# A change to a kernel

A Trainium2 kernel in raw Bass. Each change is traced through the code before it is run; then its result is given, and at the end why.

## The inputs

From the reference program:

~~~python
D_MODEL = 1024
BATCH = 1
SEQ = 256
DEPTH = 2
EPS = 1e-6
HEAD_DIM = 64
Q_BLOCK = 128
LRU_WIDTH = 512
LRU_BLOCKS = 8
LRU_BLOCK = LRU_WIDTH // LRU_BLOCKS
CONV_WIDTH = 4
LRU_C = 8.0
NSA_HEADS = 8
NSA_KV_GROUPS = 2
NSA_HPG = NSA_HEADS // NSA_KV_GROUPS
CMP_LEN = 32
CMP_STRIDE = 16
CMP_HIDDEN = 128
SLC_LEN = 64
SLC_TOPN = 8
WIN = 512
FORCE_SCORE = 1e4
DSA_HEADS = 16
DSA_KV_HEADS = 2
DSA_HPG = DSA_HEADS // DSA_KV_HEADS
IDX_HEADS = 8
IDX_DIM = 64
IDX_TOPK_MAX = 256
D_FF = -(-8 * D_MODEL // (3 * 256)) * 256
NSA_Q = NSA_HEADS * HEAD_DIM
NSA_KV = NSA_KV_GROUPS * HEAD_DIM
IN0_SIZES = (LRU_WIDTH, LRU_WIDTH, NSA_Q, NSA_KV, NSA_KV, NSA_KV, NSA_KV, NSA_KV, NSA_KV, NSA_HEADS * 3)
IN0 = sum(IN0_SIZES)
MIX0 = LRU_WIDTH + NSA_Q
IN1_SIZES = (DSA_HEADS * HEAD_DIM, DSA_KV_HEADS * HEAD_DIM, DSA_KV_HEADS * HEAD_DIM, IDX_HEADS * IDX_DIM, IDX_DIM, IDX_HEADS)
IN1 = sum(IN1_SIZES)
MIX1 = DSA_HEADS * HEAD_DIM
CTX_LEN = 256
GRID_W = 64
SGU_HEADS = 4
def setup_inputs(seed=0):
    out = dict(first_inputs(seed))
    for name, value in second_inputs(seed + 1).items():
        if name != "x":
            out[name + "_2"] = value
    return out
def setup_inputs(seed=0):
    import zlib
    import numpy as np
    out = dict(_drawn_inputs(seed))
    spreads = {}
    factors = {'l0_norm_mix': 3.662,
     'l0_norm_ffn': 3.116,
     'l0_mod_b': 3.351,
     'l0_conv_b': 5.316,
     'l0_lru_ba': 8.0,
     'l0_lru_bx': 8.0,
     'l0_cmp_pe_k': 6.521,
     'l0_cmp_w1_k': 2.673,
     'l1_norm_mix': 3.104,
     'l1_norm_ffn': 3.239,
     'l1_mod_b': 3.961,
     'ctx_2': 3.563,
     'b_ada_2': 4.067,
     'sgu_norm_2': 8.0,
     'b_sgu_2': 8.0,
     'q_lora_norm_2': 8.0,
     'kv_lora_norm_2': 8.0,
     'q_norm_2': 8.0,
     'k_norm_2': 8.0}
    for name, (base, spread) in spreads.items():
        noise = np.random.default_rng([zlib.crc32(name.encode()), seed]).standard_normal(out[name].shape)
        drawn = base * np.exp(spread * noise) if base else spread * noise
        out[name] = __import__('jax').numpy.asarray(drawn.astype(out[name].dtype))
    for name, factor in factors.items():
        out[name] = (out[name] * factor).astype(out[name].dtype)
    return out
~~~

## The kernel

This version passes the check below. Parts that the changes do not touch are left out, as marked.

~~~python
from collections import namedtuple
from contextlib import ExitStack
import numpy as np
import concourse.bass as bass
from concourse import mybir
F32 = mybir.dt.float32
ACT = mybir.ActivationFunctionType
ALU = mybir.AluOpType
X = mybir.AxisListType.X
P = 128
D = 1024
DC = D // P
T = 256
NT = T // P
# ... lines 15 to 17 left out
HD = 64
TAKEN = -3e38
NEG = -1e30
# ... lines 21 to 27 left out
NE, CAP, DE = 16, 2 * T // 16, 512
GE = P // CAP
NG = NE // GE
# ... lines 31 to 36 left out
C_CMP = C_DFTD + 256
C_CAUSAL = C_CMP + NT * 256
C_IDENT = C_CAUSAL + P
C_IOTA = C_IDENT + P
C_ROPE = C_IOTA + CAP
C_END = C_ROPE + 2 * T + P
# ... lines 43 to 74 left out
    for i, (_, matrix, s) in enumerate(ada_beside_ffn(layer)):
# ... lines 76 to 95 left out
    for layer in range(2):
# ... lines 97 to 105 left out
def program(nc, A):
    ctx = ExitStack()
    with ctx:
# ... lines 109 to 113 left out
        xT_ = sb("xT", DC * T)
        cT_ = sb("ctxT", DC * T)
        hT_ = sb("hT", DC * T)
        tab = sb("tab", C_ROPE - C_CAUSAL)
        ones = sb("ones", P)
# ... lines 119 to 127 left out
        banks = [ctx.enter_context(nc.psum_tensor(f"bank{i}", [P, 512], F32)) for i in range(8)]
# ... lines 129 to 131 left out
        xT, cT, hT = v3(xT_, 0, DC, T), v3(cT_, 0, DC, T), v3(hT_, 0, DC, T)
# ... lines 133 to 148 left out
        def mod(matrix, seg, c, n=1, cond=0):
            if matrix < 2:
                o = MODO[matrix] + seg * 8 + c
                return mods[:, o:o + n]
            o = MODO[matrix] + (seg * 8 + c) * 2 + cond
            return mods[:, o:o + 2 * n - 1:2] if n > 1 else mods[:, o:o + 1]
# ... lines 155 to 165 left out
        slot_of, before, landed, count = [], [], [], [0] * max(MOE_SLOTS)
# ... lines 167 to 188 left out
        out_copied, stored = sem("out_copied"), sem("stored")
        pe_to_dve, dve_read = sem("pe_to_dve"), sem("dve_read")
# ... lines 191 to 209 left out
        gathered, xs_ready = sem("gathered"), sem("xs_ready")
        gu_done, hid_silu, hid_ready = sem("gu_done"), sem("hid_silu"), sem("hid_ready")
        hid_turned, hid_copied, y_ready, y_read = sem("hid_turned"), sem("hid_copied"), sem("y_ready"), sem("y_read")
        weights_ready, weights_turned = sem("weights_ready"), sem("weights_turned")
        spread_done, spread_added = sem("spread_done"), sem("spread_added")
# ... lines 215 to 217 left out
            def take(self, *shape):
                n = 1
                for s in shape:
                    n *= s
                ap = scr[:, self.at:self.at + n]
                self.at += n
                assert self.at <= SCR, self.at
                if len(shape) == 2:
                    ap = ap.rearrange("p (a b) -> p a b", a=shape[0])
                elif len(shape) == 3:
                    ap = ap.rearrange("p (a b c) -> p a b c", a=shape[0], b=shape[1])
                return ap
        xn = v3(scr, 0, DC, T)
        std = scr[:, 2048:2304]
        tok_in = v3(scr, 4096, NT, D)
# ... lines 233 to 280 left out
        ada_slots = [af.take(DC, 512) for _ in range(ADA_SLOTS)]
# ... lines 282 to 311 left out
        MoeBuffers = namedtuple("MoeBuffers", "mxn mhT hidT pgw pgT pm xtok xs ys rows mstd end")
        def moe_buffers_two():
# ... lines 314 to 316 left out
            hidT = [am.take(4, P) for _ in range(2)]
            pgw = [am.take(NT, P) for _ in range(2)]
            pgT = [am.take(T) for _ in range(2)]
            pm = [am.take(NT, NE * CAP) for _ in range(2)]
            xtok = [am.take(NT, D), v3(hT_, 0, NT, D)]
            ax = Arena(0)
            xs = [ax.take(DC, P) for _ in range(2)]
            ys = [ax.take(D) for _ in range(2)]
            assert ax.at <= rows_at
            return MoeBuffers(mxn, mhT, hidT, pgw, pgT, pm, xtok, xs, ys,
                              [scr[0:NE, rows_at + i * T:rows_at + (i + 1) * T] for i in range(4)],
                              scr[:, rows_at + 4 * T:rows_at + 5 * T], am.at)
        def moe_buffers_one():
            am = Arena(0)
            hidT, pgw, pgT, pm = am.take(4, P), am.take(NT, P), am.take(T), am.take(NT, NE * CAP)
            assert am.at <= DC * T
            return MoeBuffers(cT, cT, [None, hidT], [None, pgw], [None, pgT], [None, pm],
# ... lines 334 to 337 left out
        for layer in range(2):
# ... lines 339 to 347 left out
        def source(key):
# ... lines 349 to 351 left out
            if kind == "ada":
                m, s = key[1:]
                w = A[f"l{m}_mod_w"] if m < 2 else A["w_ada_2"][m - 2]
                return cols(w, s * 512, 512)
            if kind == "in0":
                return cols(A["l0_w_in"], *in0_cols[key[1]])
            if kind == "in1":
                return cols(A["l1_w_in"], *in1_cols[key[1]])
            if kind == "in2":
                return cols(A["w_in_2"][key[1]], *in2_cols[key[2]])
            if kind == "lru":
                out = []
                for i, n in enumerate(("l0_lru_wa", "l0_lru_wx")):
                    out.append(((0, P), (i * 256, 256), A[n].rearrange("(a two) i j -> (two i) a j", two=2)))
                for i, n in enumerate(("l0_cmp_w2_k", "l0_cmp_w2_v")):
                    out.append(((0, P), (512 + i * HD, HD), A[n]))
                return out
            if kind == "cmp":
                return [((0, P), (i * 2048, 2048), A[n].rearrange("(c p) n -> p c n", p=P))
                        for i, n in enumerate(("l0_cmp_w1_k", "l0_cmp_w1_v"))]
            if kind == "out":
                layer, half = key[1:]
                w = A[f"l{layer}_w_out"]
                if layer == 0 and half == 0:
                    return [((0, P), (0, 4096), w[0:512, :].rearrange("(c p) n -> p c n", p=P))]
                out = []
                for g in range(2):
                    o = 512 + g * 256 if layer == 0 else g * 512 + half * 256
# ... lines 380 to 382 left out
            if kind == "wg" or kind == "wu":
                n = min(512, F - key[2] * 512)
                return cols(A[f"l{key[1]}_ffn_{kind}"], key[2] * 512, n)
            if kind == "wd":
                n = min(512, F - key[2] * 512)
                w = A[f"l{key[1]}_ffn_wd"][key[2] * 512:key[2] * 512 + n, :]
                return [((0, P), (0, n // P * D), w.rearrange("(c p) n -> p c n", p=P))]
            if kind == "mla":
                l = key[1]
                return [((0, P), (3072, C_END - C_ROPE), A["shape_tables"][:, C_ROPE:C_END]),
                        ((0, P), (0, 1536), A["w_uq_2"][l].rearrange("(c p) n -> p c n", p=P)),
                        ((0, P), (1536, 1024), A["w_ukv_2"][l]),
                        ((0, P), (2560, 512), A["w_sgu_2"][l].rearrange("h p q -> p h q"))]
            if kind == "tab":
                return [((0, P), (0, C_CAUSAL), A["shape_tables"][:, 0:C_CAUSAL])]
            if kind == "moe":
                return [((0, P), (0, SLOT), moe_source(*key[1:]))]
            if kind == "out2":
# ... lines 401 to 410 stand in the diff
            if len(a.shape) == 3:
                return a.rearrange("l h p -> (l h) p")
            if len(a.shape) == 2:
                return a.rearrange("a (r p) -> (a r) p", p=P)
            return a.rearrange("(r p) -> r p", p=P)
        @block.sync
        def _(sp):
            sp.dma_start(tab[:, :], A["shape_tables"][:, C_CAUSAL:C_ROPE]).then_inc(tab_loaded, 16)
            sp.dma_start(tok_in[:, :, :], A["x"][0].rearrange("(t p) d -> p t d", p=P)).then_inc(x_loaded, 16)
            def load_small():
                o = 0
                for n in VEC_NAMES[2]:
                    sp.dma_start(vec_rows[o:o + VEC_ROWS[n], 2, :], vector_rows(n)).then_inc(loads, 16)
                    o += VEC_ROWS[n]
                for n, (a, first, m) in HEAD_VECS.items():
                    o = vcol[n] - 2 * P
                    for copy in range(P // m):
                        sp.dma_start(vec_rows[o:o + 2, 2, copy * m:(copy + 1) * m], A[a][:, first:first + m])\
                            .then_inc(loads, 16)
                for i, n in enumerate(("l0_cmp_pe_k", "l0_cmp_pe_v")):
                    for j in range(2):
                        sp.dma_start(pe_rows[:, i * P + j * HD:i * P + j * HD + HD], A[n]).then_inc(loads, 16)
                sp.dma_start(cmp_mask, A["shape_tables"][:, C_CMP:C_CMP + NT * 256].rearrange(
                    "p (t n) -> p t n", t=NT)).then_inc(loads, 16)
            def load_rows(layer):
                sp.dma_start(sgu_gain, A["sgu_norm_2"][layer:layer + 1, :].to_broadcast([P, 256]))\
                    .then_inc(row_loads, 16)
                for h in range(MH):
                    lo = h % 2 * HD
                    sp.dma_start(sgu_bias[lo:lo + HD, h // 2, :],
                                 A["b_sgu_2"][layer, h:h + 1, :].to_broadcast([HD, P])).then_inc(row_loads, 16)
# ... lines 442 to 450 left out
            def load_ada(layer, first, end):
                pieces_ = ada_beside_ffn(layer)
                before = len(ada_ops[0]) if layer else 0
                for i in range(first, min(end, len(pieces_))):
                    if i == 0:
                        sp.wait_ge(slots_released, index[("out", layer, 0)][0] + 1)
                    if i >= ADA_SLOTS:
                        sp.wait_ge(ada_product_done,
# ... lines 459 to 461 left out
                    (_, _, src), = source(pieces_[i])
                    sp.dma_start(ada_slots[at % ADA_SLOTS], src).then_inc(ada_slot_loaded[at % ADA_SLOTS], 16)
            k = 0
            while k < len(pieces):
                key = pieces[k]
                if before[k] >= 0:
                    sp.wait_ge(slots_released, before[k] + 1)
                for (p0, p1), (o, n), src in source(key):
# ... lines 470 to 472 left out
                    sp.dma_start(dst, src).then_inc(slot_loaded[slot_of[k]], 16)
# ... lines 474 to 478 left out
                if key == ("in1", 1):
                    sp.wait_ge(acc_ready, 16)
                    sp.wait_ge(ada_product_done, len(ada_ops[0]))
                    sp.dma_start(tok_in2[:, :, :], A["ctx_2"][0].rearrange("(t p) d -> p t d", p=P))\
                        .then_inc(ctx_loaded, 16)
                if key == ("mla", 0) \
                        and ("mla", 0) not in pieces[:k - 1]:
                    sp.wait_ge(ada_cols, ada_total)
                    for l in range(2):
                        sp.dma_start(v3(wrt, l * P, DC, NE),
                                     A["w_router_2"][l].rearrange("(c p) n -> p c n", p=P))\
                            .then_inc(row_loads, 16)
                    load_rows(0)
# ... lines 492 to 500 stand in the diff
        CHUNKS = (0, 2, 4, 6, 1, 3, 5, 7)
        eps, zero = small[:, 119:120], small[:, 98:99]
        std_written, gelu_written, gates_written = [], [], []
        def nsa_units():
            return [(qt, c) for qt in (1, 0) for c in range(4)]
        def dsa_units():
            return [(0, 0), (1, 0), (1, 1), (0, 1), (1, 2), (0, 2), (1, 3), (0, 3)]
        def mla_units():
            return [(qt, c) for qt in range(NT) for c in range(MH // 2)]
        negs = small[:, 232:240].rearrange("p (u g s) -> p u g s", u=2, g=2)
        sums = small[:, 240:248].rearrange("p (u g s) -> p u g s", u=2, g=2)
        inverses = small[:, 248:256].rearrange("p (u g s) -> p u g s", u=2, g=2)
        @block.tensor
        def _(pe):
            n = {"dve": 0, "act": 0, "columns_read": 0, "jobs_read": 0, "piece": 0, "phase": 0, "ln": 0, "unit": 0, "ada": 0, "gu": 0,
                 "squares": 0, "x": 0, "h": 0, "fresh": False, "turned": 0, "from_act": 0, "from_dve": 0, "moe_bank": 0, "xs": 0,
                 "weights": 0, "spread": 0}
            ada_log = []
            owed = []
            def mm(out, lhsT, rhs, start=True, stop=True, signal=None):
                ins = nc.tensor.matmul(out, lhsT, rhs, start=start, stop=stop, skip_group_check=True)
                if signal is not None:
                    ins.then_inc(signal, 1)
                elif owed:
                    owed.pop(0)
                    ins.then_inc(slots_released, 1)
                return ins
            def turn(out, in_, signal=None):
                k = in_.shape[0]
                ins = nc.tensor.transpose(out, in_, ident[0:k, 0:k])
                if signal is not None:
                    ins.then_inc(signal, 1)
                return ins
            def barrier():
                n["phase"] += 1
                pe.drain().then_inc(pe_phase, 1)
# ... lines 537 to 559 left out
            def stay_busy(count):
# ... lines 561 to 563 left out
                for _ in range(count):
                    nc.tensor.matmul(b[:, 0:T], ones[:, :], tab[:, 0:T], start=True, stop=True, skip_group_check=True)
            def use(key):
                k = n["piece"]
                assert pieces[k] == key, (pieces[k], key)
                n["piece"] += 1
                pe.wait_ge(slot_loaded[slot_of[k]], landed[k])
                return slot(k)
            def release():
                owed.append(1)
            def settle():
                while owed:
                    owed.pop(0)
                    pe.drain().then_inc(slots_released, 1)
            def sum_squares(b, sq, i):
                n["squares"] += 1
                pe.wait_ge(squares_ready, n["squares"])
                mm(b[:, 0:T], ones[:, :], sq[:, CHUNKS[i], :], start=(i == 0), stop=(i == DC - 1),
# ... lines 582 to 1011 left out
            def mixers(layer, stream):
# ... lines 1013 to 1118 left out
                for c in range(2):
                    for t in range(NT):
                        for g in range(2):
                            h = 2 * c + g
                            mm(b[g * HD:(g + 1) * HD, c * T + t * P:c * T + (t + 1) * P],
                               vg[:, t, h * HD:(h + 1) * HD], wsT[:, h * P:(h + 1) * P],
                               signal=pe_to_dve if c and t and g else None)
                if stream:
                    b = bank_for_dve()
                    mm(b[:, :], swap, qraw.rearrange("p c t -> p (c t)"), signal=pe_to_dve)
                from_dve()
                for c in range(2):
                    b = bank_for_dve()
                    for s in range(2):
                        mm(b[:, 0:T], dftd[:, s, :], acs[:, s, c, :], start=(s == 0), stop=(s == 1),
                           signal=pe_to_dve if s else None)
# ... lines 1135 to 1161 left out
            def route(layer, stream):
# ... lines 1163 to 1167 left out
                for t in range(NT):
                    to_tok(b[:, t * NE:(t + 1) * NE], wr, 0, NE, t, h=mhT, signal=pe_to_dve if t else None)
                def turn_tokens(t):
                    for half in range(2):
                        b = bank_for_act()
                        for c in range(4):
                            turn(b[:, c * P:(c + 1) * P], mhT[:, half * 4 + c, t * P:(t + 1) * P],
# ... lines 1175 to 1178 left out
                for t in range(NT):
                    turn(b[0:NE, t * P:(t + 1) * P], aff[stream][:, t, :], pe_to_dve if t else None)
# ... lines 1181 to 1184 left out
                for t in range(NT):
                    turn(b[:, t * NE:(t + 1) * NE], exs[2][:, t * P:(t + 1) * P],
                         pe_to_dve if t else None)
                n["from_dve"] += 1
                n["from_act"] += 1
            def experts(layer, streams):
                m = moe_buffers[layer]
                hidT, pgw, pgT, pm, xtok, xs, ys = m.hidT, m.pgw, m.pgT, m.pm, m.xtok, m.xs, m.ys
                ns = len(streams)
                groups = NG * layer
                halves_ = 2 * NG * layer
# ... lines 1196 to 1203 left out
                def gather(g):
                    for s in streams:
                        for half in range(2):
                            n["xs"] += 1
                            b = next_bank(xs_ready, n["xs"])
                            for c in range(4):
                                cols = slice(256 * (2 * half + c // 2) + c % 2, 256 * (2 * half + c // 2 + 1), 2)
# ... lines 1211 to 1214 left out
                def turn_weights(g):
                    for i, s in enumerate(streams):
                        n["xs"] += 1
                        b = next_bank(xs_ready, n["xs"])
                        pe.wait_ge(weights_ready, halves_ + g * ns + i + 1)
                        for t in range(NT):
                            turn(b[:, t * P:(t + 1) * P], pgw[s][:, t, :], weights_turned if t else None)
                    n["weights"] = n["xs"]
                def spread(g):
                    pe.wait_ge(y_read, groups + g + 1)
                    pe.wait_ge(xs_ready, n["weights"])
                    for s in streams:
                        for j in range(4):
                            n["spread"] += 1
                            b = next_bank(spread_added, n["spread"])
                            for i in range(2):
                                c = 2 * j + i
                                mm(b[:, i * T:(i + 1) * T], ys[s][:, c * P:(c + 1) * P], pgT[s],
                                   signal=spread_done if i else None)
# ... lines 1234 to 1236 left out
                for g in range(NG):
                    pe.wait_ge(xs_ready, n["xs"])
                    for kind in range(2):
                        for s4 in range(4):
                            w = use(("moe", layer, kind, g, s4)).rearrange("p (e s n) -> p e s n", e=GE, s=2)
                            for c2 in range(2):
                                c = 2 * s4 + c2
                                for i, s in enumerate(streams):
                                    for j in range(GE):
                                        last = c2 == 1 and i == ns - 1 and j == GE - 1
# ... lines 1247 to 1249 left out
                        if kind == 0:
                            if g:
                                spread(g - 1)
                            turn_weights(g)
                    pe.drain().then_inc(gu_done, 1)
                    if g < NG - 1:
                        gather(g + 1)
                    for i, s in enumerate(streams):
                        pe.wait_ge(hid_ready, halves_ + g * ns + i + 1)
                        for f in range(4):
                            turn(banks[2 * s][:, f * P:(f + 1) * P], hid[s][:, f * P:(f + 1) * P],
                                 hid_turned if f == 3 else None)
                    for b in range(4, 8):
# ... lines 1263 to 1268 stand in the diff
                            if f == 0:
                                pe.wait_ge(hid_copied, halves_ + g * ns + i + 1)
                            for half in range(2):
                                for j in range(GE):
                                    last = half == 1 and i == ns - 1 and j == GE - 1
                                    mm(banks[4 + 2 * s + half][32 * j:32 * j + 32, :],
                                       hidT[s][:, f, 32 * j:32 * j + 32],
                                       w[:, j, half * 512:(half + 1) * 512], start=(f == 0), stop=(f == 3),
# ... lines 1277 to 1294 stand in the diff
                 "x": 0, "xn": 0, "ada": 0, "from_pe": 0, "moe_bank": 0, "gathered": 0, "weights": 0}
            def barrier():
                n["phase"] += 1
                act.drain().then_inc(act_phase, 1)
                act.wait_ge(pe_phase, n["phase"])
                act.wait_ge(dve_phase, n["phase"])
            def link(ins):
                n["chain"] += 1
                ins.then_inc(act_chain, 1)
                act.wait_ge(act_chain, n["chain"])
            def job():
                k = n["act"]
                n["act"] += 1
                act.wait_ge(pe_to_act, k + 1)
                return banks[2 + k % 2]
# ... lines 1310 to 1312 left out
            def preload(function):
                nc.scalar.activation(small[:, 118:119], ones[:, 0:1], function)
# ... lines 1315 to 1334 left out
            def ada_pieces(count):
                for _ in range(count):
# ... lines 1337 to 1396 left out
            norm_sums(xT, std, hT, False)
            ada_pieces(len(ADA_AT["start"]))
            from_dve()
            norm_shift(hT, xn, lambda c: mod(0, 0, c))
# ... lines 1401 to 1411 left out
            act.drain().then_inc(act_made_for_pe, 1)
# ... lines 1413 to 1459 left out
            for m in range(8):
                for k in (2 * m, 2 * m + 1) if m < 4 else ():
# ... lines 1462 to 1466 left out
                    act.drain().then_inc(act_made_for_dve, 1)
# ... lines 1468 to 1481 left out
            def mixers(layer, stream):
# ... lines 1483 to 1495 left out
                act.drain().then_inc(act_made_for_pe, 1)
# ... lines 1497 to 1499 left out
                if full_:
# ... lines 1501 to 1510 left out
                    act.drain().then_inc(act_made_for_dve, 1)
# ... lines 1512 to 1517 left out
                act.drain().then_inc(act_made_for_pe, 1)
# ... lines 1519 to 1521 left out
                if full_:
# ... lines 1523 to 1532 left out
                    act.drain().then_inc(act_made_for_pe, 1)
# ... lines 1534 to 1537 left out
                act.drain().then_inc(act_made_for_dve, 1)
# ... lines 1539 to 1549 left out
            def route(layer, stream):
# ... lines 1551 to 1559 left out
                for t in range(NT):
                    for half in range(2):
                        b = job()
                        nc.scalar.copy(xtok[stream][:, t, half * 512:(half + 1) * 512], b[:, :]).then_inc(act_read, 1)
                act.drain().then_inc(act_made_for_pe, 1)
            def experts(layer, streams):
                hidT, pgT, xs = moe_buffers[layer].hidT, moe_buffers[layer].pgT, moe_buffers[layer].xs
                ns = len(streams)
                groups = NG * layer
                halves_ = 2 * NG * layer
# ... lines 1570 to 1573 left out
                def take_gathered():
                    for s in streams:
                        for half in range(2):
                            n["gathered"] += 1
                            act.wait_ge(gathered, n["gathered"])
                            nc.scalar.copy(xs[s][:, 4 * half:4 * half + 4, :],
                                           next_bank()[:, :].rearrange("p (c t) -> p c t", c=4)).then_inc(xs_ready, 1)
                def take_weights():
                    for s in streams:
                        n["weights"] += 1
                        act.wait_ge(weights_turned, n["weights"])
                        nc.scalar.copy(pgT[s], next_bank()[:, 0:T]).then_inc(xs_ready, 1)
                preload(ACT.Silu)
                take_gathered()
                for g in range(NG):
# ... lines 1589 to 1591 left out
                    act.wait_ge(gu_done, groups + g + 1)
# ... lines 1593 to 1596 left out
                    for i, s in enumerate(streams):
                        act.wait_ge(hid_turned, halves_ + g * ns + i + 1)
                        nc.scalar.copy(hidT[s], banks[2 * s][:, :].rearrange("p (a b) -> p a b", a=4))\
                            .then_inc(hid_copied, 1)
# ... lines 1601 to 1608 left out
        def _(pool):
# ... lines 1610 to 1627 left out
        def _(dve):
# ... lines 1629 to 1631 left out
            def barrier():
                n["phase"] += 1
                dve.drain().then_inc(dve_phase, 1)
# ... lines 1635 to 1640 left out
            def job():
                k = n["dve"]
                n["dve"] += 1
                dve.wait_ge(pe_to_dve, k + 1)
                return banks[k % 2]
# ... lines 1646 to 1648 left out
            tt, ts_, stt = nc.vector.tensor_tensor, nc.vector.tensor_scalar, nc.vector.scalar_tensor_tensor
# ... lines 1650 to 1673 left out
            def ada_pieces(keys):
                for _, matrix, s in keys:
# ... lines 1676 to 1685 left out
                    tt(dst, src, bias, ALU.add).then_inc(ada_read, 1)
# ... lines 1687 to 1692 left out
            def ada_batch(layer, first, end):
                for k in range(first, end):
                    i, matrix, s, cond, row, c = ada_ops[layer][k]
                    at = i + (len(ada_beside_ffn(0)) if layer else 0)
                    group = n["groups"] + row // 4
# ... lines 1698 to 1789 left out
            dve.drain().then_inc(dve_made_for_pe, 1)
# ... lines 1791 to 1795 left out
            dve.drain().then_inc(dve_made_for_act, 1)
# ... lines 1797 to 1800 left out
            dve.drain().then_inc(dve_made_for_act, 1)
# ... lines 1802 to 1804 left out
            dve.drain().then_inc(dve_made_for_act, 1)
# ... lines 1806 to 1809 left out
            dve.drain().then_inc(dve_made_for_act, 1)
# ... lines 1811 to 1839 left out
            for kv in range(2):
# ... lines 1841 to 1850 left out
                dve.drain().then_inc(dve_made_for_pe, 1)
            from_act()
            link(tt(rr, aa, aa, ALU.mult))
            stt(th, rr, 1.0, th, ALU.add, ALU.mult).then_inc(dve_made_for_act, 1)
# ... lines 1855 to 1860 left out
            dve.drain().then_inc(dve_made_for_pe, 1)
# ... lines 1862 to 1864 left out
            dve.drain().then_inc(dve_chain, 1)
# ... lines 1866 to 1874 left out
            for t in range(NT):
# ... lines 1876 to 1883 left out
                dve.drain().then_inc(dve_made_for_act, 1)
# ... lines 1885 to 1899 left out
            dve.drain().then_inc(dve_made_for_pe, 1)
# ... lines 1901 to 1965 left out
            def mixers(layer, stream):
# ... lines 1967 to 1970 left out
                dve.drain().then_inc(dve_made_for_act, 1)
# ... lines 1972 to 1982 left out
                dve.drain().then_inc(dve_made_for_act, 1)
# ... lines 1984 to 1992 left out
                dve.drain().then_inc(dve_made_for_pe, 1)
# ... lines 1994 to 1998 left out
                if stream:
# ... lines 2000 to 2002 left out
                    dve.drain().then_inc(dve_chain, 1)
# ... lines 2004 to 2011 left out
                ts_(rk, b[:, 0:T], 1.0 / QKD, EPS, ALU.mult, ALU.add).then_inc(dve_read, 1)
                dve.drain().then_inc(dve_made_for_act, 1)
                if full_:
                    b = job()
                    ts_(rq, b[:, 0:T], 1.0 / QKD, EPS, ALU.mult, ALU.add).then_inc(dve_read, 1)
                    dve.wait_ge(dve_read, n["dve"])
                    dve.drain().then_inc(dve_made_for_pe, 1)
# ... lines 2019 to 2024 left out
                if full_:
                    link(nc.vector.reciprocal(ms, ms))
                    dve.wait_ge(row_loads, 16 * (2 + 5 * (layer + 1)))
                    for t in range(NT):
                        stt(vg[:, t, :], vg[:, t, :], ms[:, t:t + 1], sgu_gain, ALU.mult, ALU.mult)
                    dve.drain().then_inc(dve_made_for_pe, 1)
# ... lines 2031 to 2034 left out
                    dve.drain().then_inc(dve_made_for_act, 1)
                keys = slice(T * stream, T * stream + T)
                for g in range(2):
                    b = job()
                    spread = b[:, :].rearrange("p (c t) -> p c t", c=2)
                    tt(kTn[:, g::2, keys], kTn[:, g::2, keys], spread, ALU.mult)
                    half = slice(g * HD, (g + 1) * HD)
                    tt(kTr[half, :, keys], bc(krg[half], 1, [HD, 2, T]), spread[half], ALU.mult)\
# ... lines 2043 to 2050 left out
                dve.drain().then_inc(dve_made_for_pe, 1)
                b = job()
                sg = qrsq.rearrange("p c (t q) -> p c t q", t=NT)
                for c in range(2):
                    ins = tt(sg[:, c], b[:, c * T:(c + 1) * T].rearrange("p (t q) -> p t q", t=NT),
                             bc(sgu_bias[:, c, :], 1, [P, NT, P]), ALU.add)
                ins.then_inc(dve_read, 1)
                dve.drain().then_inc(dve_chain, 1)
# ... lines 2059 to 2061 left out
                if stream:
# ... lines 2063 to 2066 left out
                    tt(qTr, ra, rb, ALU.add)
                dve.drain().then_inc(dve_made_for_pe, 1)
# ... lines 2069 to 2079 left out
                residual(src, lambda c: mod(2 + layer, 2, c, 1, cond))
            def route(layer, stream):
                src = xT if stream else cT
# ... lines 2083 to 2086 left out
                dve.drain().then_inc(dve_made_for_act, 1)
# ... lines 2088 to 2094 left out
                dve.drain().then_inc(dve_made_for_act, 1)
                from_act()
                link(nc.vector.tensor_reduce(m2, share, X, ALU.add))
# ... lines 2098 to 2110 left out
                link(nc.vector.tensor_tensor_scan(prow, arow, zrow, 0.0, ALU.add, ALU.add))
# ... lines 2112 to 2118 left out
            def experts(layer, streams):
                m = moe_buffers[layer]
                pgw, pm, ys = m.pgw, m.pm, m.ys
                ns = len(streams)
                groups = NG * layer
                halves_ = 2 * NG * layer
# ... lines 2125 to 2128 left out
                def weigh(g):
                    for s in streams:
                        for t in range(NT):
                            ins = tt(pgw[s][:, t, :].rearrange("p (e s) -> p e s", e=GE),
                                     pm[s][:, t, g * P:(g + 1) * P].rearrange("p (e s) -> p e s", e=GE),
                                     bc(aff[s][:, t, g * GE:(g + 1) * GE], 2, [P, GE, CAP]), ALU.mult)
                        ins.then_inc(weights_ready, 1)
                def add_spread(g):
                    for s in streams:
                        dst = (cT, xT)[s]
                        for j in range(4):
                            n["spread"] += 1
                            dve.wait_ge(spread_done, n["spread"])
                            b = next_bank()
                            for i in range(2):
                                c = 2 * j + i
                                ins = stt(dst[:, c, :], b[:, i * T:(i + 1) * T], mod(2 + layer, 5, c, 1, 1 - s),
                                          dst[:, c, :], ALU.mult, ALU.add)
                            ins.then_inc(spread_added, 1)
                n["moe_bank"] += 2 * ns
                dve.drain().then_inc(dve_chain, 1)
                n["chain"] += 1
                dve.wait_ge(dve_chain, n["chain"])
                for g in range(NG):
                    weigh(g)
                    if g:
                        add_spread(g - 1)
                    n["moe_bank"] += ns
                    for i, s in enumerate(streams):
                        dve.wait_ge(hid_silu, halves_ + g * ns + i + 1)
# ... lines 2159 to 2164 stand in the diff
                            ins = nc.vector.tensor_copy(ys[s][:, half * 512:(half + 1) * 512],
# ... lines 2166 to 2171 stand in the diff
                for s in ((0, 1) if layer == 0 else (1,)):
                    route(layer, s)
                experts(layer, (0, 1) if layer == 0 else (1,))
            for c in range(0, DC, 2):
                job()
                b = banks[c // 2]
                nc.vector.tensor_copy(
                    tok_in[:, :, c * P:(c + 2) * P].rearrange("p t (c q) -> p c t q", c=2),
                    b[:, :].rearrange("p (c t q) -> p c t q", c=2, t=NT)).then_inc(out_copied, 1)
INS = ["x", "c", "l0_norm_mix", "l0_norm_ffn", "l0_mod_w", "l0_mod_b", "l0_w_in", "l0_conv_w",
       "l0_conv_b", "l0_lru_wa", "l0_lru_ba", "l0_lru_wx", "l0_lru_bx", "l0_lru_lambda",
       "l0_cmp_pe_k", "l0_cmp_w1_k", "l0_cmp_w2_k", "l0_cmp_pe_v", "l0_cmp_w1_v", "l0_cmp_w2_v",
       "l0_w_out", "l0_ffn_wg", "l0_ffn_wu", "l0_ffn_wd", "l1_norm_mix", "l1_norm_ffn", "l1_mod_w",
       "l1_mod_b", "l1_w_in", "l1_w_out", "l1_ffn_wg", "l1_ffn_wu", "l1_ffn_wd", "final_norm", "c_2",
       "ctx_2", "c_ctx_2", "w_ada_2", "b_ada_2", "w_in_2", "sgu_norm_2", "w_sgu_2", "b_sgu_2",
       "q_lora_norm_2", "w_uq_2", "kv_lora_norm_2", "w_ukv_2", "q_norm_2", "k_norm_2", "w_out_2",
       "w_router_2", "w_gate_2", "w_up_2", "w_down_2"]
def shape_tables():
    tab = np.zeros((P, C_END), np.float64)
    n = np.arange(T)
    ang = 2 * np.pi * (np.outer(n, n) % T) / T
    dft = np.stack([np.cos(ang), np.sin(ang)], 1) / np.sqrt(T)
    tab[:, C_DFTN:C_DFTN + 1024] = dft.reshape(NT, P, 2 * T).transpose(1, 0, 2).reshape(P, -1)
    d = np.arange(64)
    angd = 2 * np.pi * (np.outer(d, d) % 64) / 64
    for g in range(2):
        o = g * 64
        tab[o:o + 64, C_DFTD + o:C_DFTD + o + 64] = np.cos(angd) / 8
        tab[o:o + 64, C_DFTD + P + o:C_DFTD + P + o + 64] = -np.sin(angd) / 8
    q = np.arange(P)
    tab[:, C_CAUSAL:C_CAUSAL + P] = np.where(q[None, :] > q[:, None], NEG, 0.0)
    blk = np.arange(32)
    for t in range(NT):
        seen = (blk[None, :] * CMP_STRIDE + CMP_LEN - 1 <= (t * P + q)[:, None]) & (blk[None, :] < NBLK)
        tab[:, C_CMP + t * 256:C_CMP + (t + 1) * 256] = np.tile(np.where(seen, 0.0, NEG), (1, 8))
    tab[:, C_IDENT:C_IDENT + P] = np.eye(P)
    tab[:, C_IOTA:C_IOTA + CAP] = np.arange(1, CAP + 1)
    freqs = (np.float32(10000.0) ** (-np.arange(16, dtype=np.float32) / np.float32(16))).astype(np.float32)
    tok = np.arange(T)
    for head in range(2):
        for rc, pos in enumerate((tok // 64, tok % 64)):
            a = (freqs[:, None] * pos[None, :].astype(np.float32)).astype(np.float64)
            for hf in range(2):
                o = head * 64 + rc * 32 + hf * 16
                tab[o:o + 16, C_ROPE:C_ROPE + T] = np.cos(a)
                tab[o:o + 16, C_ROPE + T:C_ROPE + 2 * T] = np.sin(a) * (1 if hf else -1)
    tab[np.arange(P), C_ROPE + 2 * T + (np.arange(P) ^ 16)] = 1
    return tab.astype(np.float32)
# ... lines 2220 to 2236 left out
~~~

## The check

Each version is built for the chip and then run in the instruction-level simulator with its race detector on. The run must end, and the outputs must be finite and agree with the reference within bounds. A version can fail by a data race, a semaphore race, a deadlock, NaN or inf, wrong values, a read of memory that it has not written, or a refusal by the build. The simulator fills memory that was never written with NaN and refuses most reads of bytes that still belong to an earlier tile.

## Change 1, to the kernel above

~~~diff
--- before.py
+++ after.py
@@ -401,10 +401,16 @@
                 w = A["w_out_2"][key[1]][key[2] * 512:key[2] * 512 + 512, :]
                 return [((0, P), (0, 4096), w.rearrange("(c p) n -> p c n", p=P))]
             raise ValueError(key)
+        def in_halves(layer, group):
+            return layer == 1 and group == NG - 1
         def moe_source(layer, kind, group, s):
             w = A[("w_gate_2", "w_up_2", "w_down_2")[kind]][layer]
             if kind < 2:
                 return w.rearrange("(g e) (s p two) n -> g s p e (two n)", e=GE, p=P, two=2)[group, s]
+            if in_halves(layer, group):
+                if s >= 2:
+                    return w.rearrange("(g e) (f s p) (q n) -> g s q p (e f) n", e=GE, s=2, p=P, q=2)[group, 1, s - 2]
+                s *= 2
             return w.rearrange("(g e) (s p) n -> g s p e n", e=GE, p=P)[group, s]
         def vector_rows(n):
             a = A[n]
@@ -492,9 +498,11 @@
                 if key == ("mla", 1) and pieces[k - 3][0] == "moe":
                     sp.wait_ge(slots_released, k - 2)
                     load_rows(1)
-            sp.wait_ge(out_copied, DC // 2)
-            sp.dma_start(A["out"][0].rearrange("(t p) d -> p t d", p=P), tok_in[:, :, :]).then_inc(stored, 16)
-            sp.wait_ge(stored, 16)
+            for half in range(2):
+                sp.wait_ge(out_copied, 2 * half + 2)
+                sp.dma_start(A["out"][0].rearrange("(t p) d -> p t d", p=P)[:, :, half * 512:(half + 1) * 512],
+                             tok_in[:, :, half * 512:(half + 1) * 512]).then_inc(stored, 16)
+            sp.wait_ge(stored, 2 * 16)
         N_LOADS = 16 * (len(VEC_NAMES[2]) + 6 + 4 + 1)
         N_EARLY = 16 * (len(VEC_NAMES[0]) + len(VEC_NAMES[1]))
         LAYERS = 2
@@ -1263,6 +1271,9 @@
                         if bank_free[b] is not None:
                             pe.wait_ge(*bank_free[b])
                         bank_free[b] = (y_read, groups + g + 1)
+                    if in_halves(layer, g):
+                        last_group(groups + g, halves_ + g * ns, hidT[1], ys[1], pgT[1])
+                        return
                     for f in range(4):
                         w = use(("moe", layer, 2, g, f)).rearrange("p (e n) -> p e n", e=GE)
                         for i, s in enumerate(streams):
@@ -1277,18 +1288,56 @@
                                        signal=slots_released if last else None)
                     pe.drain().then_inc(y_ready, 1)
                 spread(NG - 1)
+            def last_group(group, turned_, hidT, ys, pgT):
+                def whole_rows(f):
+                    w = use(("moe", 1, 2, NG - 1, f)).rearrange("p (e n) -> p e n", e=GE)
+                    for half in range(2):
+                        for j in range(GE):
+                            mm(banks[6 + half][32 * j:32 * j + 32, :], hidT[:, 2 * f, 32 * j:32 * j + 32],
+                               w[:, j, half * 512:(half + 1) * 512], start=(f == 0), stop=False)
+                def half_rows(half):
+                    w = use(("moe", 1, 2, NG - 1, 2 + half)).rearrange("p (e f n) -> p e f n", e=GE, f=2)
+                    for f in range(2):
+                        for j in range(GE):
+                            mm(banks[6 + half][32 * j:32 * j + 32, :], hidT[:, 2 * f + 1, 32 * j:32 * j + 32],
+                               w[:, j, f, :], start=False, stop=(f == 1))
+                    pe.drain().then_inc(y_ready, 1)
+                def spread_half(half):
+                    for q in (2 * half, 2 * half + 1):
+                        pe.wait_ge(y_read, group + 1 + q)
+                        n["spread"] += 1
+                        for i in range(2):
+                            c = 2 * q + i
+                            mm(banks[q][:, i * T:(i + 1) * T], ys[:, c * P:(c + 1) * P], pgT,
+                               signal=spread_done if i else None)
+                def turn_half(half):
+                    for q in (2 * half, 2 * half + 1):
+                        pe.wait_ge(spread_added, n["spread_first"] + q + 1)
+                        for i in range(2):
+                            for t in range(NT):
+                                turn(banks[4 + q % 2][:, i * T + t * P:i * T + (t + 1) * P],
+                                     xT[:, 2 * q + i, t * P:(t + 1) * P], pe_to_dve if i and t else None)
+                n["spread_first"] = n["spread"]
+                pe.wait_ge(hid_copied, turned_ + 1)
+                pe.wait_ge(xs_ready, n["weights"])
+                whole_rows(0)
+                whole_rows(1)
+                half_rows(0)
+                spread_half(0)
+                for _ in range(4):
+                    nc.tensor.matmul(banks[2][:, 0:T], ones[:, :], tab[:, 0:T], start=True, stop=True,
+                                     skip_group_check=True)
+                turn_half(0)
+                half_rows(1)
+                spread_half(1)
+                pe.wait_ge(out_copied, 2)
+                turn_half(1)
             for layer in range(LAYERS):
                 mixers(layer, 0)
                 mixers(layer, 1)
                 for s in ((0, 1) if layer == 0 else (1,)):
                     route(layer, s)
                 experts(layer, (0, 1) if layer == 0 else (1,))
-            for c in range(DC):
-                b = banks[c // 2]
-                pe.wait_ge(spread_added, n["spread"] - 3 + c // 2)
-                for t in range(NT):
-                    turn(b[:, (c % 2) * T + t * P:(c % 2) * T + (t + 1) * P],
-                         xT[:, c, t * P:(t + 1) * P], pe_to_dve if c % 2 and t else None)
         @block.scalar
         def _(act):
             n = {"act": 0, "phase": 0, "ln": 0, "chain": 0, "gu": 0, "unit": 0, "from_dve": 0,
@@ -2159,6 +2208,9 @@
                         tt(hid[s], hid[s], banks[2 * s + 1][:, :], ALU.mult).then_inc(hid_ready, 1)
                     if g < NG - 1:
                         n["moe_bank"] += 2 * ns
+                    if in_halves(layer, g):
+                        last_group(groups + g, ys[1])
+                        return
                     dve.wait_ge(y_ready, groups + g + 1)
                     for s in streams:
                         for half in range(2):
@@ -2166,6 +2218,31 @@
                                                         banks[4 + 2 * s + half][:, :])
                     ins.then_inc(y_read, 1)
                 add_spread(NG - 1)
+            def last_group(group, ys):
+                def take(half):
+                    dve.wait_ge(y_ready, group + 1 + half)
+                    for q in (2 * half, 2 * half + 1):
+                        nc.vector.tensor_copy(ys[:, q * T:(q + 1) * T],
+                                              banks[6 + half][:, q % 2 * T:(q % 2 + 1) * T]).then_inc(y_read, 1)
+                def add(half):
+                    for q in (2 * half, 2 * half + 1):
+                        n["spread"] += 1
+                        dve.wait_ge(spread_done, n["spread"])
+                        for i in range(2):
+                            c = 2 * q + i
+                            ins = stt(xT[:, c, :], banks[q][:, i * T:(i + 1) * T], mod(3, 5, c, 1, 0), xT[:, c, :],
+                                      ALU.mult, ALU.add)
+                        ins.then_inc(spread_added, 1)
+                def copy_out(half):
+                    for q in (2 * half, 2 * half + 1):
+                        job()
+                        nc.vector.tensor_copy(
+                            tok_in[:, :, q * T:(q + 1) * T].rearrange("p t (c q) -> p c t q", c=2),
+                            banks[4 + q % 2][:, :].rearrange("p (c t q) -> p c t q", c=2, t=NT)).then_inc(out_copied, 1)
+                for half in range(2):
+                    take(half)
+                    add(half)
+                    copy_out(half)
             for layer in range(LAYERS):
                 mixers(layer, 0)
                 mixers(layer, 1)
~~~

### Trace

1. The hunks in order.
   - Hunk 1: `in_halves(layer, group)`, true only for layer 1, group NG - 1. `moe_source` gets a split layout of `w_down_2` for that group.
   - Hunk 2 (SP tail): the single store of `tok_in` becomes two half-column stores, waiting on `out_copied` 2 and 4, then on `stored` 32.
   - Hunk 3 (PE, `experts`): for the last group, `last_group(...)` and `return` replace the down loop and `spread(NG - 1)`.
   - Hunk 4 (PE): adds `last_group`, touching banks 0 to 7, `y_ready`, `y_read`, `spread_done`, `spread_added`, `pe_to_dve`, `out_copied`. Removes the closing loop of turns over `range(DC)`.
   - Hunk 5 (DVE, `experts`): `last_group(groups + g, ys[1])` and `return`.
   - Hunk 6 (DVE): adds `last_group` with `take`, `add`, `copy_out`. Its six context lines run from old line 2166 to 2171 and end at `mixers(layer, 1)`.

2. Weight layout. CAP = 2*256//16 = 32, GE = 4, NG = 4, DE = 512. For s = 0 and 1, `s *= 2` selects row chunks 0 and 2, and `whole_rows(f)` multiplies by `hidT[:, 2 * f, ...]`, chunks 0 and 2. For s = 2 and 3, `(f s p)` with s index 1 selects chunk 2f+1, and q = s - 2 selects the column half. In `(e f)` the e stride is 512*1024 and the f stride 256*1024 with count 2, so the two merge. The slot then holds 8 x 512 = 4096 elements as e, f, n, and `half_rows` reads `w[:, j, f, :]` against `hidT[:, 2 * f + 1, ...]`. Every chunk meets its own rows. The lines that build `dst` (470 to 472) are left out; the piece has the full slot size and three dims, as other pieces do.

3. Do the missing `slots_released` increments matter? The old down loop signalled one per piece; `whole_rows` and `half_rows` signal none. These four pieces are the last expert pieces of layer 1. A later load would need them only if a slot were reused among these four. The slot count, in `MOE_SLOTS`, is left out, so this cannot be settled from the printed lines. It is only a possible stall.

4. y counters. `groups` = 4 and g = 3, so `group` = 7 on PE and DVE. Seven earlier groups gave `y_ready` = 7 and `y_read` = 7. PE's `half_rows(0)` drains and makes `y_ready` 8, then `half_rows(1)` makes it 9. DVE `take(0)` waits for 8, `take(1)` for 9. `take` increments `y_read` four times, to 8, 9, 10, 11. PE `spread_half` waits `group + 1 + q` = 8, 9 and then 10, 11. These agree. Does `take(0)` wait on something behind `spread_half(0)`? No: `half_rows(0)` precedes it on PE.

5. Spread counters. PE sets `n["spread_first"] = n["spread"]` and signals `spread_done` once per q. DVE waits on the same running count and increments `spread_added` once per q. `turn_half` waits `spread_first + q + 1`. For q = 0 that is the first new increment, for q = 3 the fourth. These agree. `mod(3, 5, c, 1, 0)` equals the old `mod(2 + layer, 5, c, 1, 1 - s)` for layer 1, s = 1.

6. Banks. The y sums go to banks 6 and 7, as before with s = 1. Each begins with `start=(f == 0)` per 32-partition quadrant, which by the Trainium skill's PSUM page clears the bits of that bank and quadrant, and the later chunks accumulate. The two halves are in different banks. Spread uses banks 0 to 3. Banks 2 and 3 held gate/up and the turned `hid`; PE has waited on `hid_ready` and on `hid_copied` at `turned_ + 1`, so their readers are done. The four filler matmuls in bank 2 precede `spread_half(1)` on the same queue, which starts over with `start=True`. Banks 4 and 5 were cleared for reuse by the `bank_free` waits; the second use waits `out_copied` 2, which DVE posts after copying both. DVE copies from bank 6 while PE may work in banks 0, 2, 4, 5 or 7: different banks, so no collision there.

7. SBUF. DVE now writes `tok_in`, `scr[:, 4096:6144]`, while PE still has `half_rows(1)` and `spread_half(1)` to run, reading `hidT`, `ys` and `pgT`. In `moe_buffers_one`, `hidT` and `pgT` come from `Arena(0)` with `am.at <= DC * T` = 2048, below 4096 if that arena counts in `scr`, as `take` does. The place of `ys` is in left-out lines 334 to 337, so an overlap cannot be settled here. The halves of `tok_in` are disjoint columns, and each store waits for its two copies.

8. The DVE tail. Does every job still have a signal? `job()` is `dve.wait_ge(pe_to_dve, k + 1)` with k rising by one per call. Call N the number of jobs before the end of the kernel. In the old code PE's closing loop gave one `pe_to_dve` for each odd c, four in all, and the DVE closing loop `for c in range(0, DC, 2): job()` took four, N+1 to N+4. In the new code PE's loop is gone. `turn_half` signals when `i and t`, once per q, again four: `pe_to_dve` ends at N+4.

9. On DVE, `copy_out(0)` calls `job()` for q = 0, 1 and `copy_out(1)` for q = 2, 3: waits for N+1 to N+4, all served. `return` in the g loop leaves only `experts`, not the block function. After `experts(1)` the layer loop ends and DVE reaches the next statement. The printed kernel has there `for c in range(0, DC, 2):` with `job()`, `b = banks[c // 2]` and the copy to `tok_in` that increments `out_copied`. Does a hunk remove it? Hunk 6 ends at old line 2171, `mixers(layer, 1)`; the loop lies below that, and no later hunk exists. It stays.

10. Its first trip calls `job()` a fifth time past N and waits for `pe_to_dve` at N+5. PE has ended its block after `turn_half(1)`, and no later PE instruction increments the semaphore. Could the passing code hold spare increments? Each `job` k picks its bank by its count and relies on signal k+1 for its own result, and the old closing loop's four jobs paired with exactly four signals; a spare would let earlier jobs read early. So N+5 is not reached, and DVE stops for ever.

11. SP does not stop: `out_copied` reaches 4 from `copy_out`, both stores go out and `stored` reaches 32. The output may even be complete, but the DVE program cannot finish, and the run must end.

12. Weighing. The layouts, y counts, spread counts and banks close. The `ys` placement and the slot count stay open in left-out lines. The leftover DVE loop is certain on every schedule: four waits on `pe_to_dve` with no increments left for them. The forecast is a hang on the vector queue at the end of the kernel.

Verdict before the run: it deadlocks (chance of passing: 3 in 100).

### Result

The version deadlocked.

~~~text
DeadlockException: Deadlock detected!
simulate(): machine quiescent with 9 timeline(s) still parked — deadlock:
  Core 0: DVE is stuck at I-11167 (TensorCopy, kernel.py:2255): pe_to_dve (Sem120) is 81 and must be >= 82. Everything found on this core that adds to it has run; PE I-6905 (Matmult, kernel.py:538) is the last in program order.
  Core 0: PE is stuck at I-11182 (EventSemaphore, just after kernel.py:538): barrier_Pool_Activation_PE_DVE_SP_release (Sem97) is 0 and must be >= 1. PL I-11189 (EventSemaphore) would add 4, but comes 1 instruction after I-11188, where PL is stuck.
  Core 0: PL is stuck at I-11188 (EventSemaphore, just after kernel.py:1668): barrier_Pool_Activation_PE_DVE_SP_gather (Sem96) is 3 and must be >= 4. DVE I-11183 (Drain, just after kernel.py:2255) would add 1, but comes 5 instructions after I-11167, where DVE is stuck.
  Core 0: SP is stuck at I-11186 (EventSemaphore, just after kernel.py:503): barrier_Pool_Activation_PE_DVE_SP_release (Sem97) is 0 and must be >= 1. PL I-11189 (EventSemaphore) would add 4, but comes 1 instruction after I-11188, where PL is stuck.
  Core 0: ACT is stuck at I-11180 (EventSemaphore, just after kernel.py:1648): barrier_Pool_Activation_PE_DVE_SP_release (Sem
~~~

## Trying a fix

Steps 9 and 10 found this: DVE's I-11167, a `TensorCopy`, wants `pe_to_dve` 82, with 81 reached and every adder run, so N is 77. The repair must remove the superseded DVE loop; restoring PE turns would output each column twice.

~~~diff
--- before.py
+++ after.py
@@ -2250,10 +2250,4 @@
                     route(layer, s)
                 experts(layer, (0, 1) if layer == 0 else (1,))
-            for c in range(0, DC, 2):
-                job()
-                b = banks[c // 2]
-                nc.vector.tensor_copy(
-                    tok_in[:, :, c * P:(c + 2) * P].rearrange("p t (c q) -> p c t q", c=2),
-                    b[:, :].rearrange("p (c t q) -> p c t q", c=2, t=NT)).then_inc(out_copied, 1)
 INS = ["x", "c", "l0_norm_mix", "l0_norm_ffn", "l0_mod_w", "l0_mod_b", "l0_w_in", "l0_conv_w",
        "l0_conv_b", "l0_lru_wa", "l0_lru_ba", "l0_lru_wx", "l0_lru_bx", "l0_lru_lambda",
~~~

With the loop gone, DVE's last wait is for 81, which PE supplies, and `out_copied` ends at 4 as SP expects. SP, already at the closing barrier, has passed its `stored` wait, so the loads and stores do not stall. The patch adds no wait and no write. What remains is a hidden fault: wrong values from the split `w_down_2` layout, or an overlap with the left-out place of `ys`. Both look unlikely. Chance of passing: 89 in 100.

The patched version passed the check.

The run confirms that with the old DVE loop gone the program ends and its outputs agree with the reference; the patched version was not run on a chip. The patch cures the fault and gives up nothing of the change: the two half stores and both `last_group` functions stay. Restoring PE's turns would have copied each column into `tok_in` twice, but SP would still have stored each half once. The halves of the change were not tested one by one. No other printed place shows the same slip.

## Why change 1 failed

A wait for a count above the total of all increments never ends: that rule comes from the code and the message. Before the change PE's closing loop gave one signal for each `job()` of DVE's closing loop, and that pairing protected the lines. A chip would hang as well (not run): the Trainium skill's page on debugging hangs names an unsatisfiable semaphore wait as a cause.

The trace in hindsight. The cause was reached before the run: steps 8 to 10 decided it. The bank list in step 6 is too wide: while DVE copies from bank 6, the `y_read` waits in `spread_half(0)` hold PE at bank 0 at most, so it cannot yet be in banks 2, 4, 5 or 7; that there is no collision stands. Step 3 (slot reuse) and step 7 (place of `ys`) rested on left-out lines and were left open; the patched version keeps those lines, so in the simulator neither stops the run nor spoils the result. Step 11's claim that SP does not stop at its stores agrees with SP being parked at the end barrier.

To carry over. When a closing stage is moved into an earlier function on several engines, check that the old loop is deleted on each of them, and count all of a semaphore's increments against the waits left on each engine up to the end of its program.
